# Start of the MoE block: early up-projection rounding, clearing of the spare hidden columns, activation-table preload and PE filler products

A Trainium2 kernel in raw Bass, reviewed for correctness before it was run.

## The reference

~~~python
import jax, jax.numpy as jnp
from jax import lax
import numpy as np
D_MODEL = 1024
BATCH = 1
SEQ = 256
DEPTH = 2
BLOCK = 128
EPS = 1e-6
ROPE_BASE = 10000.0
MLA_HEADS = 8
MLA_NOPE = 64
MLA_ROPE = 32
MLA_V = 64
MLA_Q_RANK = 384
MLA_KV_RANK = 256
RET_HEADS = 8
RET_DK = 64
RET_DV = 128
SWA_HEADS = 16
SWA_KV_HEADS = 2
SWA_DIM = 64
WINDOW = 128
SB_HEADS = 8
SB_DIM = 64
D_FF = 3584
N_EXPERTS = 8
TOP_K = 2
MOE_BLOCK = 256
AB_SPLITS = (MLA_Q_RANK, MLA_KV_RANK, MLA_ROPE, RET_HEADS * RET_DK, RET_HEADS * RET_DK, RET_HEADS * RET_DV, RET_HEADS * RET_DV)
AB_IN = sum(AB_SPLITS)
AB_MIX = MLA_HEADS * MLA_V + RET_HEADS * RET_DV
CD_SPLITS = (SWA_HEADS * SWA_DIM, SWA_KV_HEADS * SWA_DIM, SWA_KV_HEADS * SWA_DIM, SB_HEADS * SB_DIM, SB_HEADS * SB_DIM, SB_HEADS * SB_DIM)
CD_IN = sum(CD_SPLITS)
CD_MIX = SWA_HEADS * SWA_DIM + SB_HEADS * SB_DIM
kernel_name = "hybrid_mla_retention_swa_stickbreak_moe"
def _split(x, sizes):
    return jnp.split(x, [int(i) for i in np.cumsum(sizes)[:-1]], axis=-1)
def _rmsnorm(x, g):
    xf = x.astype(jnp.float32)
    y = xf * lax.rsqrt(jnp.mean(xf * xf, axis=-1, keepdims=True) + EPS)
    return (y * g.astype(jnp.float32)).astype(x.dtype)
def _rope(x, pos):
    half = x.shape[-1] // 2
    inv_freq = ROPE_BASE ** (-jnp.arange(half, dtype=jnp.float32) / half)
    ang = pos.astype(jnp.float32)[:, None] * inv_freq[None, :]
    cos = jnp.cos(ang)[:, None, :]
    sin = jnp.sin(ang)[:, None, :]
    xf = x.astype(jnp.float32)
    x1, x2 = xf[..., :half], xf[..., half:]
    return jnp.concatenate([x1 * cos - x2 * sin, x1 * sin + x2 * cos], axis=-1).astype(x.dtype)
def _to_blocks(t):
    B, S = t.shape[:2]
    return jnp.moveaxis(t.reshape((B, S // BLOCK, BLOCK) + t.shape[2:]), 1, 0)
def _from_blocks(t):
    t = jnp.moveaxis(t, 0, 1)
    return t.reshape((t.shape[0], t.shape[1] * t.shape[2]) + t.shape[3:])
def _causal_softmax_attention(q, k, v):
    S = q.shape[1]
    scale = q.shape[-1] ** -0.5
    kpos = jnp.arange(S)
    def block(args):
        qi, i = args
        s = jnp.einsum('bqhd,bkhd->bhqk', qi, k, preferred_element_type=jnp.float32) * scale
        qpos = i * BLOCK + jnp.arange(BLOCK)
        s = jnp.where(kpos[None, :] <= qpos[:, None], s, -jnp.inf)
        p = jax.nn.softmax(s, axis=-1)
        return jnp.einsum('bhqk,bkhd->bqhd', p.astype(v.dtype), v)
    return _from_blocks(lax.map(block, (_to_blocks(q), jnp.arange(S // BLOCK))))
def _retention(q, k, v):
    B, S, H, dk = q.shape
    dv = v.shape[-1]
    log_gamma = jnp.log1p(-(2.0 ** (-5.0 - jnp.arange(H, dtype=jnp.float32))))
    idx = jnp.arange(BLOCK, dtype=jnp.float32)
    rel = idx[:, None] - idx[None, :]
    decay_in = jnp.where(rel >= 0, jnp.exp(log_gamma[:, None, None] * jnp.maximum(rel, 0.0)), 0.0)
    q_decay = jnp.exp(log_gamma[:, None] * (idx + 1.0))
    k_decay = jnp.exp(log_gamma[:, None] * (BLOCK - 1.0 - idx))
    chunk_decay = jnp.exp(log_gamma * BLOCK)
    qc = _to_blocks(q.astype(jnp.float32))
    kc = _to_blocks(k.astype(jnp.float32)) * (dk ** -0.5)
    vc = _to_blocks(v.astype(jnp.float32))
    inner = jnp.einsum('nbqhd,nbkhd->nbhqk', qc, kc) * decay_in[None, None]
    out_inner = jnp.einsum('nbhqk,nbkhv->nbqhv', inner, vc)
    kv_chunk = jnp.einsum('nbkhd,hk,nbkhv->nbhdv', kc, k_decay, vc)
    def step(state, kv):
        return state * chunk_decay[None, :, None, None] + kv, state
    _, prev = lax.scan(step, jnp.zeros((B, H, dk, dv), jnp.float32), kv_chunk)
    out_cross = jnp.einsum('nbqhd,hq,nbhdv->nbqhv', qc, q_decay, prev)
    return _from_blocks(out_inner + out_cross)
def _head_groupnorm(y, g):
    B, S, H, dv = y.shape
    mu = jnp.mean(y, axis=-1, keepdims=True)
    var = jnp.mean(jnp.square(y - mu), axis=-1, keepdims=True)
    yn = (y - mu) * lax.rsqrt(var + EPS)
    return yn.reshape(B, S, H * dv) * g.astype(jnp.float32)
def _mixer_mla_retention(h, w_in, q_norm, w_uq, kv_norm, w_ukv, ret_gn, w_out):
    B, S, _ = h.shape
    pos = jnp.arange(S)
    q_lat, kv_lat, k_rope, rq, rk, rv, rg = _split(h @ w_in, AB_SPLITS)
    qh = (_rmsnorm(q_lat, q_norm) @ w_uq).reshape(B, S, MLA_HEADS, MLA_NOPE + MLA_ROPE)
    kvh = (_rmsnorm(kv_lat, kv_norm) @ w_ukv).reshape(B, S, MLA_HEADS, MLA_NOPE + MLA_V)
    q = jnp.concatenate([qh[..., :MLA_NOPE], _rope(qh[..., MLA_NOPE:], pos)], axis=-1)
    k_pe = jnp.broadcast_to(_rope(k_rope[:, :, None, :], pos), (B, S, MLA_HEADS, MLA_ROPE))
    k = jnp.concatenate([kvh[..., :MLA_NOPE], k_pe], axis=-1)
    mla = _causal_softmax_attention(q, k, kvh[..., MLA_NOPE:]).reshape(B, S, MLA_HEADS * MLA_V)
    ret = _retention(_rope(rq.reshape(B, S, RET_HEADS, RET_DK), pos),
                     _rope(rk.reshape(B, S, RET_HEADS, RET_DK), pos),
                     rv.reshape(B, S, RET_HEADS, RET_DV))
    ret = jax.nn.silu(rg.astype(jnp.float32)) * _head_groupnorm(ret, ret_gn)
    mixed = jnp.concatenate([mla, ret.astype(h.dtype)], axis=-1)
    return mixed @ w_out
def _alibi_slopes(n):
    return 2.0 ** (-8.0 * jnp.arange(1, n + 1, dtype=jnp.float32) / n)
def _sliding_window_sink_attention(q, k, v, sinks):
    B, S, HQ, d = q.shape
    HKV = k.shape[2]
    G = HQ // HKV
    nb = S // WINDOW
    scale = d ** -0.5
    def band(t):
        tb = t.reshape(B, nb, WINDOW, HKV, d)
        prev = jnp.pad(tb, ((0, 0), (1, 0), (0, 0), (0, 0), (0, 0)))[:, :-1]
        return jnp.moveaxis(jnp.concatenate([prev, tb], axis=2), 1, 0)
    qb = jnp.moveaxis(q.reshape(B, nb, WINDOW, HKV, G, d), 1, 0)
    slopes = _alibi_slopes(HQ).reshape(HKV, G)[:, :, None, None]
    sink = sinks.astype(jnp.float32).reshape(HKV, G)[None, :, :, None, None]
    dist = jnp.arange(WINDOW)[:, None] + WINDOW - jnp.arange(2 * WINDOW)[None, :]
    in_window = (dist >= 0) & (dist < WINDOW)
    dist_f = dist.astype(jnp.float32)
    def block(args):
        qi, ki, vi, i = args
        s = jnp.einsum('bqhgd,bkhd->bhgqk', qi, ki, preferred_element_type=jnp.float32) * scale - slopes * dist_f
        valid = in_window & (((i - 1) * WINDOW + jnp.arange(2 * WINDOW)) >= 0)[None, :]
        s = jnp.where(valid, s, -jnp.inf)
        m = jnp.maximum(jnp.max(s, axis=-1, keepdims=True), sink)
        p = jnp.exp(s - m)
        p = p / (jnp.sum(p, axis=-1, keepdims=True) + jnp.exp(sink - m))
        return jnp.einsum('bhgqk,bkhd->bqhgd', p.astype(vi.dtype), vi)
    out = lax.map(block, (qb, band(k), band(v), jnp.arange(nb)))
    return jnp.moveaxis(out, 0, 1).reshape(B, S, HQ * d)
def _stick_breaking_attention(q, k, v):
    S = q.shape[1]
    scale = q.shape[-1] ** -0.5
    kpos = jnp.arange(S)
    def block(args):
        qi, i = args
        z = jnp.einsum('bqhd,bkhd->bhqk', qi, k, preferred_element_type=jnp.float32) * scale
        qpos = i * BLOCK + jnp.arange(BLOCK)
        before = kpos[None, :] < qpos[:, None]
        log_keep = jnp.where(before, jax.nn.log_sigmoid(-z), 0.0)
        log_after = lax.cumsum(log_keep, axis=3, reverse=True) - log_keep
        a = jnp.where(before, jnp.exp(jax.nn.log_sigmoid(z) + log_after), 0.0)
        return jnp.einsum('bhqk,bkhd->bqhd', a.astype(v.dtype), v)
    return _from_blocks(lax.map(block, (_to_blocks(q), jnp.arange(S // BLOCK))))
def _mixer_swa_stickbreak(h, w_in, sinks, w_out):
    B, S, _ = h.shape
    sq, sk, sv, bq, bk, bv = _split(h @ w_in, CD_SPLITS)
    swa = _sliding_window_sink_attention(sq.reshape(B, S, SWA_HEADS, SWA_DIM),
                                         sk.reshape(B, S, SWA_KV_HEADS, SWA_DIM),
                                         sv.reshape(B, S, SWA_KV_HEADS, SWA_DIM), sinks)
    sb = _stick_breaking_attention(bq.reshape(B, S, SB_HEADS, SB_DIM),
                                   bk.reshape(B, S, SB_HEADS, SB_DIM),
                                   bv.reshape(B, S, SB_HEADS, SB_DIM)).reshape(B, S, SB_HEADS * SB_DIM)
    return jnp.concatenate([swa, sb], axis=-1) @ w_out
def _swiglu(h, w_gate, w_up, w_down):
    return (jax.nn.silu(h @ w_gate) * (h @ w_up)) @ w_down
def _moe(h, router, w_gate, w_up, w_down):
    B, S, D = h.shape
    T = B * S
    TK = T * TOP_K
    xf = h.reshape(T, D)
    logits = (xf @ router).astype(jnp.float32)
    top_logits, top_idx = lax.top_k(logits, TOP_K)
    gates = jax.nn.softmax(top_logits, axis=-1)
    expert = top_idx.reshape(-1).astype(jnp.int32)
    token = jnp.repeat(jnp.arange(T, dtype=jnp.int32), TOP_K)
    gate = gates.reshape(-1)
    order = jnp.argsort(expert)
    se, st, sg = expert[order], token[order], gate[order]
    counts = jnp.zeros((N_EXPERTS,), jnp.int32).at[expert].add(1)
    padded = ((counts + MOE_BLOCK - 1) // MOE_BLOCK) * MOE_BLOCK
    pad_end = jnp.cumsum(padded)
    pad_start = pad_end - padded
    grp_start = jnp.cumsum(counts) - counts
    dest = pad_start[se] + (jnp.arange(TK, dtype=jnp.int32) - grp_start[se])
    cap = -(-TK // MOE_BLOCK) * MOE_BLOCK + N_EXPERTS * MOE_BLOCK
    nblk = cap // MOE_BLOCK
    buf_tok = jnp.zeros((cap,), jnp.int32).at[dest].set(st)
    buf_gate = jnp.zeros((cap,), jnp.float32).at[dest].set(sg)
    blk_start = jnp.arange(nblk, dtype=jnp.int32) * MOE_BLOCK
    blk_exp = jnp.minimum(jnp.searchsorted(pad_end, blk_start, side='right'), N_EXPERTS - 1)
    xg = xf[buf_tok].reshape(nblk, MOE_BLOCK, D)
    def expert_block(args):
        xb, e = args
        return (jax.nn.silu(xb @ w_gate[e]) * (xb @ w_up[e])) @ w_down[e]
    yg = lax.map(expert_block, (xg, blk_exp)).reshape(cap, D)
    out = jnp.zeros((T, D), h.dtype).at[buf_tok].add((yg * buf_gate[:, None]).astype(h.dtype))
    return out.reshape(B, S, D)
def setup_inputs(seed: int = 0) -> dict:
    key = jax.random.key(seed)
    ks = iter(jax.random.split(key, 32))
    NE = (DEPTH + 1) // 2
    NO = DEPTH // 2
    def w(shape, fan_in):
        return jax.random.normal(next(ks), shape, jnp.float32) * (fan_in ** -0.5)
    def gain(shape):
        return 1.0 + 0.02 * jax.random.normal(next(ks), shape, jnp.float32)
    return {
        'x': jax.random.normal(next(ks), (BATCH, SEQ, D_MODEL), jnp.float32),
        'ab_norm': gain((NE, D_MODEL)),
        'ab_w_in': w((NE, D_MODEL, AB_IN), D_MODEL),
        'mla_q_norm': gain((NE, MLA_Q_RANK)),
        'mla_w_uq': w((NE, MLA_Q_RANK, MLA_HEADS * (MLA_NOPE + MLA_ROPE)), MLA_Q_RANK),
        'mla_kv_norm': gain((NE, MLA_KV_RANK)),
        'mla_w_ukv': w((NE, MLA_KV_RANK, MLA_HEADS * (MLA_NOPE + MLA_V)), MLA_KV_RANK),
        'ret_gn': gain((NE, RET_HEADS * RET_DV)),
        'ab_w_out': w((NE, AB_MIX, D_MODEL), AB_MIX),
        'ffn_norm': gain((NE, D_MODEL)),
        'ffn_w_gate': w((NE, D_MODEL, D_FF), D_MODEL),
        'ffn_w_up': w((NE, D_MODEL, D_FF), D_MODEL),
        'ffn_w_down': w((NE, D_FF, D_MODEL), D_FF),
        'cd_norm': gain((NO, D_MODEL)),
        'cd_w_in': w((NO, D_MODEL, CD_IN), D_MODEL),
        'swa_sinks': 0.5 * jax.random.normal(next(ks), (NO, SWA_HEADS), jnp.float32),
        'cd_w_out': w((NO, CD_MIX, D_MODEL), CD_MIX),
        'moe_norm': gain((NO, D_MODEL)),
        'moe_router': w((NO, D_MODEL, N_EXPERTS), D_MODEL),
        'moe_w_gate': w((NO, N_EXPERTS, D_MODEL, D_FF), D_MODEL),
        'moe_w_up': w((NO, N_EXPERTS, D_MODEL, D_FF), D_MODEL),
        'moe_w_down': w((NO, N_EXPERTS, D_FF, D_MODEL), D_FF),
        'final_norm': gain((D_MODEL,)),
    }
def reference(x, ab_norm, ab_w_in, mla_q_norm, mla_w_uq, mla_kv_norm, mla_w_ukv, ret_gn, ab_w_out,
              ffn_norm, ffn_w_gate, ffn_w_up, ffn_w_down, cd_norm, cd_w_in, swa_sinks, cd_w_out,
              moe_norm, moe_router, moe_w_gate, moe_w_up, moe_w_down, final_norm):
    h = x
    for layer in range(DEPTH):
        i = layer // 2
        if layer % 2 == 0:
            h = h + _mixer_mla_retention(_rmsnorm(h, ab_norm[i]), ab_w_in[i], mla_q_norm[i], mla_w_uq[i],
                                         mla_kv_norm[i], mla_w_ukv[i], ret_gn[i], ab_w_out[i])
            h = h + _swiglu(_rmsnorm(h, ffn_norm[i]), ffn_w_gate[i], ffn_w_up[i], ffn_w_down[i])
        else:
            h = h + _mixer_swa_stickbreak(_rmsnorm(h, cd_norm[i]), cd_w_in[i], swa_sinks[i], cd_w_out[i])
            h = h + _moe(_rmsnorm(h, moe_norm[i]), moe_router[i], moe_w_gate[i], moe_w_up[i], moe_w_down[i])
    return _rmsnorm(h, final_norm)
_drawn_inputs = setup_inputs
def setup_inputs(seed=0):
    import zlib
    import numpy as np
    out = dict(_drawn_inputs(seed))
    spreads = {}
    factors = {'mla_q_norm': 8.0,
     'mla_kv_norm': 3.275,
     'ret_gn': 3.955,
     'cd_norm': 3.147,
     'swa_sinks': 26.665,
     'final_norm': 7.989,
     'ffn_norm': 3.0,
     'moe_norm': 4.513}
    for name, (base, spread) in spreads.items():
        noise = np.random.default_rng([zlib.crc32(name.encode()), seed]).standard_normal(out[name].shape)
        drawn = base * np.exp(spread * noise) if base else spread * noise
        out[name] = __import__('jax').numpy.asarray(drawn.astype(out[name].dtype))
    for name, factor in factors.items():
        out[name] = (out[name] * factor).astype(out[name].dtype)
    return out
~~~

## The kernel before

This version passed the check below.

Parts that the change does not touch are left out, as marked.

~~~python
from contextlib import ExitStack
import concourse.bass as bass
from concourse import mybir
F32 = mybir.dt.float32
F32R = mybir.dt.float32r
I32 = mybir.dt.int32
U32 = mybir.dt.uint32
ALU = mybir.AluOpType
ACT = mybir.ActivationFunctionType
AX = mybir.AxisListType.X
P = 128
TB = 2
D = 1024
KD = D // P
EPS = 1e-6
MASKED = -1e30
Q_RANK, KV_RANK, ROPE = 384, 256, 32
RET_H, RET_DK, RET_DV = 8, 64, 128
AB_IN = 3744
A_KV, A_KR, A_RQK, A_RV, A_RG = 384, 640, 672, 1696, 2720
MLA_H, MLA_D, NOPE = 8, 96, 64
CD_IN = 2816
SWA_H, SWA_KV, HD = 16, 2, 64
C_SK, C_SV, C_BQ, C_BK, C_BV = 1024, 1152, 1280, 1792, 2304
SB_H = 8
MIX = 1536
KM = MIX // P
FF = 3584
FC = 512
NFC = FF // FC
NE = 8
CAP = 128
PLACES = 96
PARTS = 3
AB_UNITS = 32
UNIT = 1024
NBUF = 4
SLOT = 2048
SLOT_BYTES = SLOT * 4
U_AB_IN = 0
U_AB_OUT = U_AB_IN + AB_UNITS
U_FFN = U_AB_OUT + KM
U_CD_IN = U_FFN + 12 * NFC
CD_UNITS = 22
U_CD_OUT = U_CD_IN + CD_UNITS
U_MOE = U_CD_OUT + KM
MOE_SLOTS = 14
# ... lines 48 to 52 left out
CONST_WIDTHS = dict(
# ... lines 54 to 60 left out
NCONST = _at
FIRST_CONST = CONST_AT["incl"]
def trunk(nc, x, consts, decay_t, ab_w_in, w_uq, w_ukv, ab_w_out, f_gate, f_up, f_down,
          cd_w_in, cd_w_out, router, m_gate, m_up, m_down, moe_gain, final_gain, out):
    with ExitStack() as ctx:
# ... lines 66 to 68 left out
        H_AT, XN_AT, XT_AT, SPLIT_AT = 0, 8192, 16384, 32768
        RING_AT = SPLIT_AT + 32768
        CONST_BYTES = 4 * NCONST
        CONST_OFF = RING_AT + 7 * SLOT_BYTES
        ROW = 256
        ARENA = (base + CONST_OFF + CONST_BYTES + 1024 + ROW - 1) // ROW * ROW - base
        SMALL = ARENA - 1024
        RINGB_AT = (229344 - 7 * SLOT_BYTES) // ROW * ROW - base
# ... lines 77 to 165 left out
        h_rows = nc.dram_tensor("h_rows", (256 + CAP, D), F32).ap()
        xn_rows = nc.dram_tensor("xn_rows", (256, D), F32).ap()
# ... lines 168 to 172 left out
        PRE_HI_AT = (CONST_OFF + 4 * (CONST_AT["cos_m"] + 40), ARENA, ARENA + 4096, XN_AT)
# ... lines 174 to 187 left out
        pb = [ctx.enter_context(nc.psum_tensor(f"bank{i}", [P, 512], F32))[:, :] for i in range(8)]
        def sem(name):
            return ctx.enter_context(nc.semaphore(name))
# ... lines 191 to 261 left out
        def mm3(out_, a_hi, a_lo, b_hi, b_lo, first, last, **kw):
            nc.tensor.matmul(out_, a_hi, b_hi, start=first, stop=False, **kw)
            nc.tensor.matmul(out_, a_hi, b_lo, start=False, stop=False, **kw)
            return nc.tensor.matmul(out_, a_lo, b_hi, start=False, stop=last, **kw)
        def hi_unit(act, src, buf, width, full, unit):
            act.wait_ge(*full)
            act.wait_ge(unit_used, unit + 1)
            nc.scalar.activation(w_hi[:, buf, 0:width], src, ACT.Copy).then_inc(hi_ready, 1)
        def lo_unit(dve, src, buf, width, unit):
            dve.wait_ge(hi_ready, unit + 1)
            nc.vector.tensor_tensor(w_lo[:, buf, 0:width], src, f32(w_hi[:, buf, 0:width]),
                                    ALU.subtract).then_inc(split_ready, 1)
        def sums_of_squares(act, use, by_block):
# ... lines 275 to 279 left out
            act.wait_ge(sq_done, 2 * use + 2)
            nc.scalar.activation(rms, ss, ACT.Sqrt, bias=const("eps", 0, 1), scale=1.0 / D).then_inc(rms_done, 1)
        def inverse_rms(dve, use):
            dve.wait_ge(rms_done, use + 1)
            nc.vector.reciprocal(rstd, rms).then_inc(rstd_done, 1)
        def turned_act(act, use, gain, dst, ks=range(KD)):
            for k in ks:
                act.wait_ge(xT_banked, 4 * use + k // 2 + 1)
                nc.scalar.activation(dst[:, k, :], norm_bank(use, k), ACT.Copy,
                                     scale=const(gain, k, k + 1)).then_inc(xT_hi_done, 1)
        def turned_dve(dve, use, gain, ks=range(KD)):
            for k in ks:
# ... lines 292 to 318 left out
        AB_CHUNKS = ((A_KV, 288), (0, 384), (A_RQK, 512), (A_RQK + 512, 512), (A_RV, 512), (A_RV + 512, 512),
                     (A_RG, 512), (A_RG + 512, 512))
        L0_UNITS = AB_UNITS + KM
        OUT_SLOTS, OUT_LOADED = (6, 0, 1, 2, 3, 6), (2, 5, 5, 5, 5, 3)
        MLA_S, MLA_PT, MLA_V, RT_BANK = 4, 5, 6, 7
        R_BANK = (7, 7, 7, 6, 7, 6, 7, 6)
        RET_AT = {24: (0,), 25: (1,), 26: (2, 3), 27: (4, 5), 28: (6, 7)}
        RET_V_AT = {26: (0,), 27: (1, 2), 28: (3,), 29: (4, 5), 30: (6, 7)}
        RT_AT = {16: 0, 18: 1, 20: 2, 22: 3}
# ... lines 328 to 361 left out
        def l0_act(act):
# ... lines 363 to 371 left out
            def latent_rms(src, width, at):
# ... lines 373 to 377 left out
                nc.scalar.activation(rs4[:, at:at + 2], ss4[:, at:at + 2], ACT.Sqrt, bias=const("eps", 0, 1),
                                     scale=1.0 / width).then_inc(lat_rms, 1)
            def keys_values(tb):
                act.wait_ge(qkv_banked, tb + 1)
# ... lines 382 to 391 left out
            def queries(tb):
# ... lines 393 to 398 left out
                ins.then_inc(qh_done, 1)
            def heads_turned(dst, banked, done, scale, part):
                act.wait_ge(banked, part + 1)
                for b in range(2):
# ... lines 403 to 423 left out
            def mixed_hi(k):
# ... lines 425 to 430 left out
                nc.scalar.activation(mixT_part(k, mla_hi, ret_hi), mixT_bank(k), ACT.Copy,
                                     scale=const("g_mix", k, k + 1)).then_inc(mixT_hi_done, 1)
            def deviations(g):
                act.wait_ge(gn_var, g + 1)
# ... lines 435 to 811 left out
        CD_CHUNKS = ((C_SK, 256), (0, 512), (512, 512), (C_BQ, 512), (C_BK, 512), (C_BV, 512))
        CHUNK_END = (2, 6, 10, 14, 18, 22)
        L1_UNITS = CD_UNITS + KM
        S_BANKS, SWA_BANK, SB_BANK, Z_BANKS = (4, 5), 7, 6, (0, 1)
        T_BANKS = (4, 5, 6, 0, 1, 2, 3, 0, 1)
        T_BLOCKS = (8, 0, 2, 4, 6, 10, 12, 14, 16)
# ... lines 818 to 823 left out
        CD_SLOTS = [count_load(s) for s in (6, 0, 1, 2, 3, 4, 5, 6, 0, 1, 2)]
# ... lines 825 to 856 left out
        Z_AT = {20: 0, 23: 2, 25: 4, 27: 6}
        LN_AT = {21: 0, 24: 2, 26: 4, 28: 6}
        LOG_AT = {22: 0, 24: 2, 26: 4, 28: 6}
        WEIGHTS_AT = {23: 0, 25: 2, 27: 4, 29: 6}
        WEIGH_AT = {24: 0, 26: 2, 28: 4, 30: 6}
# ... lines 862 to 869 left out
        def l1_act(act):
            def evac(c):
# ... lines 872 to 883 left out
                ins.then_inc(cd_evac, 1)
            def cT_out(r, scale):
                act.wait_ge(cT_banked, r + 1)
                b = T_BLOCKS[r]
                nc.scalar.activation(cT[:, b:b + 2, :].rearrange("p b t -> p (b t)"), pb[T_BANKS[r]], ACT.Copy,
                                     scale=scale).then_inc(cT_act, 1)
            def exponentials(i):
                n = MLA_H + i
# ... lines 892 to 975 left out
        def l1_dve(dve):
# ... lines 977 to 1065 left out
            for n in range(1, 4):
                dve.wait_ge(hi_ready, U_MOE + n + 1)
                nc.vector.tensor_tensor(pre_lo[n], pre_src(n), f32(pre_hi[n]), ALU.subtract).then_inc(
                    split_ready, 2 if n == 1 else 1)
# ... lines 1070 to 1245 left out
        F_SLOT = dict(g=0, u=2, d=4)
        F_BEFORE = dict(g=5, u=5, d=1)
# ... lines 1248 to 1263 left out
        def f_hi(act, kind, c, first, units=range(4)):
            for u in units:
# ... lines 1266 to 1272 left out
                act.wait_ge(unit_used, first + u + 1)
                nc.scalar.activation(f_split(w_hi, u), f_block(kind, u), ACT.Copy).then_inc(hi_ready, 1)
        def f_lo(dve, kind, first, units=range(4)):
            for u in units:
                if kind == "d":
                    lo_unit(dve, f_src(kind, u // 2, u % 2), u, UNIT, first + u)
                    continue
                dve.wait_ge(hi_ready, first + u + 1)
                nc.vector.tensor_tensor(f_split(w_lo, u), f_block(kind, u), f32(f_split(w_hi, u)),
                                        ALU.subtract).then_inc(split_ready, 1)
# ... lines 1283 to 1316 left out
        G_LAST = U_FFN + 8 + 12 * (NFC - 2)
        def f_down_pe(pe, first, start, stop, fT_hi=fT_hi, fT_lo=fT_lo):
            for t in range(4):
                pe.wait_ge(split_ready, first + t + 1)
                for tb in range(TB):
                    for n in range(2):
                        w, tk = slice(n * 512, n * 512 + 512), slice(tb * P, tb * P + P)
                        ins = mm3(pb[4 + 2 * tb + n], fT_hi[:, t, tk], fT_lo[:, t, tk], w_hi[:, t, w],
                                  w_lo[:, t, w], start and t == 0, stop and t == 3, skip_group_check=True)
                ins.then_inc(unit_used, 1)
        def f_down_last(pe, first):
            for n in range(2):
                for t in range(4):
                    if n == 0:
                        pe.wait_ge(split_ready, first + t + 1)
                    for tb in range(TB):
                        w, tk = slice(n * 512, n * 512 + 512), slice(tb * P, tb * P + P)
                        ins = mm3(pb[4 + 2 * tb + n], fT_last_hi[:, t, tk], fT_last_lo[:, t, tk], w_hi[:, t, w],
                                  w_lo[:, t, w], False, t == 3, skip_group_check=True)
                    if n:
# ... lines 1337 to 1341 left out
        def f_silu_act(act, c, j):
            act.wait_ge(f_gated, 4 * c + (j + 1))
            nc.scalar.activation(fg[:, j, :], fg[:, j, :], ACT.Silu).then_inc(f_silu, 1)
        def f_gate_part(act, c, j, unit):
            act.wait_ge(unit_used, unit + (1 + NBUF))
# ... lines 1347 to 1401 left out
        def f_diag_dve(dve):
            inverse_rms(dve, 1)
            dve.wait_ge(rstd_done, 2)
            for tb in range(TB):
                nc.vector.tensor_scalar(f_diag[:, tb, :], const("ident"), rstd[:, tb:tb + 1], None,
                                        ALU.mult).then_inc(f_diag_done, 1)
        def f_rows_dve(dve):
# ... lines 1409 to 1479 left out
        UPE = 2 * len(plan)
        SC_BANKS = (6, 7, 2, 3)
        m_slot = [(m + 7) % MOE_SLOTS for m in range(len(plan))]
        M_BEFORE = [loaded[s] for s in range(MOE_SLOTS)]
        def m_loaded(m, q):
            s = m_slot[m]
            return slot_full[s], 16 * (3 * q + (M_BEFORE[s] + m // MOE_SLOTS + 1))
        def m_done(m, q):
            return split_ready, UPE * q + (U_MOE + 2 * m + 2)
        def m_used(kind, c, q):
            return unit_used, UPE * q + (U_MOE + 4 * items.index((kind, c)) + 4 + NBUF)
        def m_load(sp, m, e):
            kind, c, half = plan[m]
# ... lines 1493 to 1527 left out
        def m_units(item):
            n0 = 4 * items.index(item)
            return [(n // 2, n % 2, n, (U_MOE + n) % NBUF) for n in range(n0, n0 + 4)]
        def m_hi(act, item, q, units=slice(0, 4)):
            for m, u, n, buf in m_units(item)[units]:
                hi_unit(act, m_src(m, u), buf, UNIT, m_loaded(m, q), UPE * q + (U_MOE + n))
        def m_lo(dve, item, q, units=slice(0, 4)):
            for m, u, n, buf in m_units(item)[units]:
                lo_unit(dve, m_src(m, u), buf, UNIT, UPE * q + (U_MOE + n))
        LAST = NFC - 1
        def gather_act(act, r, q):
# ... lines 1539 to 1553 left out
        def turn_rows(pe, r):
            for kk in range(4):
                k = 4 * r + kk
                ins = nc.tensor.transpose(pb[2 + r][:, kk * P:kk * P + P], xe_rows[:, k * P:k * P + P],
                                          const("ident"))
            ins.then_inc(gather_banked, 1)
        def one(e):
            return slice(e, e + 1) if isinstance(e, int) else bass.ds(e, 1)
        def prepare_pick(dve, e, part):
            for tb in range(TB):
                nc.vector.tensor_scalar(pick_r[:, tb, :], const("iota", PLACES * part + 1, PLACES * part + CAP + 1),
                                        posm[:, one(e), tb], None, ALU.is_equal).then_inc(pick_done, 1)
        def rows_pe(pe, q):
            pe.wait_ge(pick_done, 2 * q + 2)
            for tb in range(TB):
                ins = nc.tensor.matmul(pb[7][:, 0:NE + 1], pick[:, tb, :], tok_gate[:, tb, :], start=tb == 0,
                                       stop=tb == 1)
            ins.then_inc(rows_banked, 1)
        def rows_dve(dve, e, q, part):
            dve.wait_ge(rows_banked, q + 1)
            found = pb[7][:, 0:1]
            nc.vector.tensor_scalar(spare_row, found, 0.0, const("spare"), ALU.is_equal, ALU.mult).then_inc(spare_done, 1)
            nc.vector.tensor_scalar(row_from, found, -1.0, 0.0, ALU.add, ALU.max)
            nc.vector.tensor_copy(gate_next, pb[7][:, one(e + 1)])
            dve.wait_ge(spare_done, q + 1)
            nc.vector.scalar_tensor_tensor(out=row_next, in0=found, scalar=-1.0, in1=spare_row, op0=ALU.add,
                                           op1=ALU.add).then_inc(rows_done, 1)
        def moe_gp(gp, part):
            q0 = NE * part
            if part:
                gp.wait_ge(sc_done, 4 * part + 4)
            else:
                gp.wait_ge(h_done, 4 * 3)
            gp.dma_start(h_rows[0:256, :].rearrange("(b p) d -> p b d", p=P), h).then_inc(h_out, 16)
            if not part:
                gp.wait_ge(rows_scaled, TB)
                gp.dma_start(xn_rows.rearrange("(b p) d -> p b d", p=P), xn).then_inc(xn_out, 16)
            for q in range(q0, q0 + NE - 1):
                gp.wait_ge(rows_done, q + 2)
                gp.wait_ge(gather_banked, 2 * q + 2)
                gp.wait_ge(xn_out, 16)
                gp.indirect_dma_start(out=xe_rows, out_offset=None, in_=xn_rows,
                                      in_offset=bass.IndirectOffsetOnAxis(ap=row_from, axis=0)).then_inc(rows_in, 16)
                gp.wait_ge(row_ready, q + 1)
                gp.wait_ge(y_scaled, 2 * q + 4)
                gp.wait_ge(h_out, 16 * (part + 1))
                gp.indirect_dma_start(out=h_rows, out_offset=bass.IndirectOffsetOnAxis(ap=row_to, axis=0),
                                      in_=y_rows, in_offset=None, compute_op=ALU.add).then_inc(added, 16)
                gp.wait_ge(added, 16 * (q - part + 1))
                gp.sem_inc(row_free, 1)
            most = fullest(gp, part)
            gp.dma_start(h, h_rows[0:256, :].rearrange("(b p) d -> p b d", p=P)).then_inc(h_back, 16)
            gp.wait_ge(h_back, 16 * (part + 1))
            return most
        def moe_act(act, part):
            def silu_(c, q):
                act.wait_ge(*m_used("g", c, q))
                act.wait_ge(h_banked, 7 * q + max(c, 1))
                nc.scalar.activation(eh[c % 2], pb[2 * (c % 2)][0:PLACES], ACT.Silu).then_inc(e_silu, 1)
            def turned(c, q):
                act.wait_ge(h_banked, 7 * q + (c + 2))
                if c >= 2:
                    act.wait_ge(*m_used("d", c - 2, q))
                else:
                    act.wait_ge(unit_used, UPE * q + (U_MOE + NBUF))
                nc.scalar.activation(hT_hi[c % 2][:, :, 0:PLACES], pb[6][:, 0:4 * PLACES].rearrange("p (j t) -> p j t", j=4),
                                     ACT.Copy).then_inc(hT_done, 1)
            def spare_zero():
                for t in hT_hi + hT_lo:
                    nc.scalar.activation(t[:, :, PLACES:P], const("ident").rearrange("p (j t) -> p j t", j=4), ACT.Copy,
                                         scale=0.0).then_inc(zero_set, 1)
            def outputs(q, last):
                act.wait_ge(row_ready, q + 1)
                for n in range(2):
                    if last and n == 0:
                        act.wait_ge(y_left, part + 1)
                    else:
                        act.wait_ge(*m_used("d", LAST, q))
                    dst = y_hi if last else y_rows
                    nc.scalar.activation(dst[:, n * 512:n * 512 + 512], pb[4 + n][0:PLACES], ACT.Copy,
                                         scale=place_gate).then_inc(y_scaled, 1)
            def expert(e, q, last):
                for c in range(1, NFC):
                    m_hi(act, ("g", c), q)
                    m_hi(act, ("u", c), q)
                    turned(c - 1, q)
                    silu_(c, q)
                    m_hi(act, ("d", c - 1), q)
                m_hi(act, ("d", LAST), q, slice(0, 2))
                turned(LAST, q)
                m_hi(act, ("d", LAST), q, slice(2, 4))
                if last:
                    outputs(q, True)
                    return
                for r in range(2):
                    gather_act(act, r, q + 1)
                m_hi(act, ("g", 0), q + 1, slice(0, 3))
                outputs(q, False)
                m_hi(act, ("g", 0), q + 1, slice(3, 4))
                m_hi(act, ("u", 0), q + 1)
                silu_(0, q + 1)
            q0 = NE * part
            if part:
                m_hi(act, ("g", 0), q0)
                for r in range(2):
                    gather_act(act, r, q0)
            if part:
                m_hi(act, ("u", 0), q0)
            else:
                act.wait_ge(first_banked, 2)
                for n in range(2, 4):
                    m, src, buf = early_up(n)
                    act.wait_ge(*m_loaded(m, 0))
                    nc.scalar.activation(w_hi[:, buf, :], src, ACT.Copy).then_inc(hi_ready, 1)
            silu_(0, q0)
            if not part:
                spare_zero()
            with act.Fori(0, NE - 1) as e:
                expert(e, e + q0, False)
            most = fullest(act, part)
            expert(NE - 1, q0 + NE - 1, True)
            if part:
                act.wait_ge(sc_done, 4 * part + 8)
            return most
        def moe_dve(dve, part):
            def product(c, q):
                dve.wait_ge(*m_used("u", c, q))
                dve.wait_ge(e_silu, 7 * q + (c + 1))
                nc.vector.tensor_tensor(eh[c % 2], eh[c % 2], pb[2 * (c % 2) + 1][0:PLACES], ALU.mult).then_inc(e_prod, 1)
            def rest(c, q):
                dve.wait_ge(hT_done, 7 * q + (c + 1))
                nc.vector.tensor_tensor(hT_lo[c % 2][:, :, 0:PLACES],
                                        pb[6][:, 0:4 * PLACES].rearrange("p (j t) -> p j t", j=4),
                                        f32(hT_hi[c % 2][:, :, 0:PLACES]), ALU.subtract).then_inc(hT_lo_done, 1)
            def outputs_rest(q):
                for n in range(2):
                    w = slice(n * 512, n * 512 + 512)
                    dve.wait_ge(y_scaled, 2 * q + (n + 3))
                    nc.vector.scalar_tensor_tensor(out=y_lo[:, w], in0=pb[4 + n][0:PLACES], scalar=place_gate,
                                                   in1=f32(y_hi[:, w]), op0=ALU.mult,
                                                   op1=ALU.subtract).then_inc(y_done, 1)
            def add():
                dve.wait_ge(h_back, 16 * (part + 1))
                for s in range(4):
# ... lines 1698 to 1700 left out
            def expert(e, q, last):
                for c in range(1, NFC):
# ... lines 1703 to 1710 left out
                    if c == 1:
                        if last:
                            dve.wait_ge(pgt_banked, part + 1)
                            nc.vector.tensor_scalar(pickT.rearrange("p b t -> p (b t)"), pb[7][0:PLACES, 0:256], 0.0, None,
                                                    ALU.is_gt).then_inc(pickT_done, 1)
                        else:
                            prepare_pick(dve, e + 1, part)
                    if c == 2:
                        dve.wait_ge(row_free, q + (1 - part))
                        nc.vector.tensor_copy(place_gate, gate_next[0:PLACES])
                        nc.vector.tensor_copy(row_to, row_next[0:PLACES]).then_inc(row_ready, 1)
                    if c == 3 and not last:
                        dve.wait_ge(row_ready, q + 1)
                        rows_dve(dve, e + 1, q + 1, part)
# ... lines 1725 to 1745 left out
            else:
                gates(dve)
                m_lo(dve, ("u", 0), 0, slice(2, 3))
                dve.wait_ge(unit_used, U_MOE + 4 + NBUF)
                rows_scale(dve, 0)
                m_lo(dve, ("u", 0), 0, slice(3, 4))
# ... lines 1752 to 1759 left out
        def moe_pe(pe, part):
            def gate_up(kind, c, q, units=slice(0, 4)):
                bank = pb[2 * (c % 2) + (kind == "u")]
                for m, u, n, buf in m_units((kind, c))[units]:
                    pe.wait_ge(split_ready, UPE * q + (U_MOE + n + 1))
                    for kk in range(2):
                        k = 4 * plan[m][2] + 2 * u + kk
                        w = slice(kk * 512, kk * 512 + 512)
                        ins = mm3(bank, xe_hi[:, k, :], xe_lo[:, k, :], w_hi[:, buf, w], w_lo[:, buf, w],
                                  k == 0, k == KD - 1)
                    ins.then_inc(unit_used, 1)
            def turn(c, q):
# ... lines 1772 to 1774 left out
                for j in range(4):
                    ins = nc.tensor.transpose(pb[6][:, j * PLACES:j * PLACES + PLACES], eh[c % 2][:, j * P:j * P + P],
                                              const("ident")[0:PLACES, 0:PLACES])
                ins.then_inc(h_banked, 1)
            def down(c, q, units=slice(0, 4)):
                pe.wait_ge(hT_lo_done, 7 * q + (c + 1))
                if c == 0:
                    pe.wait_ge(zero_set, 4)
                    pe.wait_ge(y_scaled, 2 * q + 2)
                for m, u, n, buf in m_units(("d", c))[units]:
                    t = 2 * plan[m][2] + u
                    pe.wait_ge(split_ready, UPE * q + (U_MOE + n + 1))
                    for nn in range(2):
                        w = slice(nn * 512, nn * 512 + 512)
                        ins = mm3(pb[4 + nn], hT_hi[c % 2][:, t, :], hT_lo[c % 2][:, t, :], w_hi[:, buf, w],
                                  w_lo[:, buf, w], c == 0 and t == 0, c == LAST and t == 3)
                    ins.then_inc(unit_used, 1)
            def down_last(q):
                pe.wait_ge(hT_lo_done, 7 * q + (LAST + 1))
                units = m_units(("d", LAST))
                for t, nn in ((0, 0), (0, 1), (1, 0), (1, 1), (2, 0), (3, 0), (2, 1), (3, 1)):
                    m, u, n, buf = units[t]
                    w = slice(nn * 512, nn * 512 + 512)
                    if nn == 0:
                        pe.wait_ge(split_ready, UPE * q + (U_MOE + n + 1))
                    ins = mm3(pb[4 + nn], hT_hi[LAST % 2][:, t, :], hT_lo[LAST % 2][:, t, :], w_hi[:, buf, w],
                              w_lo[:, buf, w], False, t == 3)
                    if (t, nn) == (3, 0):
                        ins.then_inc(y_left, 1)
# ... lines 1804 to 1814 left out
            def expert(q, last):
                for c in range(1, NFC):
# ... lines 1817 to 1819 left out
                    if c == 1 and last:
                        pe.wait_ge(rows_done, q + 1)
                        pe.wait_ge(pick_done, 2 * q + 2)
                        for tb in range(TB):
                            ins = nc.tensor.transpose(pb[7][0:PLACES, tb * P:tb * P + P], pick[:, tb, 0:PLACES], const("ident"))
                        ins.then_inc(pgt_banked, 1)
                    if c == 2 and not last:
                        pe.wait_ge(rows_done, q + 1)
                        rows_pe(pe, q + 1)
# ... lines 1829 to 1874 left out
        def route_pe(pe):
# ... lines 1876 to 1883 left out
                                               router_sb[:, k, :], start=(k, tb) == (0, 0), stop=k == KD - 1,
                                               skip_group_check=True)
                return ins
            def turn_right(tb):
                pe.wait_ge(h_done, 11 + tb)
                for k in range(4, KD):
                    ins = nc.tensor.transpose(norm_bank(3, k)[:, tb * P:tb * P + P], h[:, tb, k * P:k * P + P],
                                              const("ident"))
                    if tb and k % 2:
                        ins.then_inc(xT_banked, 1)
            def unread_products(n):
                for _ in range(n):
                    nc.tensor.matmul(pb[0][:, 0:256], ones_r, exact_r, start=True, stop=True)
            pe.wait_ge(router_in, 16)
            turn_right(0)
            logits(range(2))
            turn_right(1)
            logits(range(2, KD)).then_inc(logits_banked, 1)
            pe.wait_ge(exact_set, 2)
            unread_products(9)
            pe.wait_ge(sel_done, 1)
            nc.tensor.matmul(pb[5][:, 0:16], strict_r, sel_r, start=True, stop=False, skip_group_check=True)
            for a in (8, 16):
                nc.tensor.matmul(pb[5][:, a:a + 8], ones_r, sel_r[:, 0:NE], start=False, stop=False,
                                 skip_group_check=True)
            nc.tensor.matmul(pb[5][:, 16:24], ones_r, sel_r[:, NE:2 * NE], start=False, stop=True,
                             skip_group_check=True).then_inc(pos_banked, 1)
            unread_products(6)
        def first_bank(j):
            return pb[(2, 3, 1, 6)[j]][:, 0:256]
        def first_pe(pe):
            pe.wait_ge(pick_done, 2)
            pe.wait_ge(rstd_done, 4)
            for tb in range(TB):
                ins = nc.tensor.matmul(pb[0][:, 0:1], pick[:, tb, :], rstd[:, tb:tb + 1], start=tb == 0, stop=tb == 1)
            ins.then_inc(rstd_banked, 1)
            for r in range(2):
                w = slice(512 * r, 512 * r + 512)
                for tb in range(TB):
                    pe.wait_ge(h_lo_done, 2 * tb + r + 1)
                    nc.tensor.matmul(pb[6 + r], pick_r[:, tb, :], h_hi[:, tb, w], start=tb == 0, stop=False)
                    ins = nc.tensor.matmul(pb[6 + r], pick_r[:, tb, :], h_lo[:, tb, w], start=False, stop=tb == 1)
                ins.then_inc(first_banked, 1)
            for k in range(KD):
                if k % 4 == 0:
                    pe.wait_ge(first_scaled, k // 4 + 1)
                ins = nc.tensor.transpose(first_bank(k // 2)[:, (k % 2) * P:(k % 2) * P + P],
                                          first_rows[:, k * P:k * P + P], const("ident"))
                if k % 2:
                    ins.then_inc(first_turned, 1)
            for n in range(4):
                pe.wait_ge(first_lo, n + 1)
                pe.wait_ge(early_lo_done, 1)
                pe.wait_ge(split_ready, U_MOE + n + 1)
                for kk in range(2):
                    k, w = 2 * n + kk, slice(kk * 512, kk * 512 + 512)
                    ins = mm3(pb[0], xe_hi[:, k, :], xe_lo[:, k, :], pre_hi[n][:, w], pre_lo[n][:, w], k == 0,
                              k == KD - 1)
                ins.then_inc(unit_used, 1)
        def early_up(n):
            m, u, _, buf = m_units(("u", 0))[n]
            return m, m_src(m, u), buf
        def route_act(act):
            for n in range(1, 4):
                act.wait_ge(unit_used, U_CD_OUT + 8 + NBUF)
                act.wait_ge(slot_full[7 + n // 2], 16 * (M_BEFORE[7 + n // 2] + 1))
                nc.scalar.activation(pre_hi[n], pre_src(n), ACT.Copy).then_inc(hi_ready, 2 if n == 1 else 1)
            nc.scalar.preload_act_table(ACT.Sqrt)
            act.wait_ge(z_banked, SB_H)
            for dst, name in ((strict_r, "strict"), (ones_r, "ones")):
# ... lines 1954 to 1957 left out
                act.wait_ge(sq_done, 6 + tb)
                nc.scalar.activation(unread, h[:, tb, :], ACT.Square, accum_out=ss[:, tb:tb + 1]).then_inc(sq_done, 1)
            def rounded(tb, w):
                act.wait_ge(unit_used, U_CD_OUT + 11 + tb + NBUF)
                nc.scalar.activation(h_hi[:, tb, w], h[:, tb, w], ACT.Copy).then_inc(h_hi_done, 1)
            square_sums(0)
            rounded(0, slice(0, D))
            rounded(1, slice(0, 512))
            act.wait_ge(h_done, 12)
            rounded(1, slice(512, D))
            for k in (6, 7):
                act.wait_ge(xT_banked, 12 + k // 2 + 1)
                nc.scalar.activation(xT32[:, xT32_at[k], :], norm_bank(3, k), ACT.Copy,
                                     scale=const("g_moe", k, k + 1)).then_inc(x32_act, 1)
            square_sums(1)
            act.wait_ge(sq_done, 8)
            nc.scalar.activation(rms, ss, ACT.Sqrt, bias=const("eps", 0, 1), scale=1.0 / D).then_inc(rms_done, 1)
            for n in range(2):
                m, src, buf = early_up(n)
                act.wait_ge(*m_loaded(m, 0))
                act.wait_ge(unit_used, U_CD_OUT + 9 + n + NBUF)
                nc.scalar.activation(w_hi[:, buf, :], src, ACT.Copy).then_inc(hi_ready, 1)
            nc.scalar.preload_act_table(ACT.Exp)
            for j in range(4):
                act.wait_ge(first_turned, j + 1)
                nc.scalar.activation(xe_hi[:, 2 * j:2 * j + 2, :].rearrange("p k t -> p (k t)"),
                                     first_bank(j), ACT.Copy).then_inc(first_hi, 1)
            act.wait_ge(shifted, 1)
            nc.scalar.activation(ex, shf, ACT.Exp).then_inc(exp_logits, 1)
        def rows_scale(dve, tb):
            nc.vector.scalar_tensor_tensor(out=xn[:, tb, :], in0=h[:, tb, :], scalar=rstd[:, tb:tb + 1],
                                           in1=g_moe_row, op0=ALU.mult, op1=ALU.mult).then_inc(rows_scaled, 1)
        def early_lo(dve, n):
            _, src, buf = early_up(n)
            dve.wait_ge(hi_ready, U_MOE + 4 + n + 1)
            nc.vector.tensor_tensor(w_lo[:, buf, :], src, f32(w_hi[:, buf, :]), ALU.subtract).then_inc(split_ready, 1)
        def route_dve(dve):
            def rest(tb, r):
                w = slice(512 * r, 512 * r + 512)
                dve.wait_ge(h_hi_done, 1 if tb == 0 else 2 + r)
                nc.vector.tensor_tensor(h_lo[:, tb, w], h[:, tb, w], f32(h_hi[:, tb, w]),
                                        ALU.subtract).then_inc(h_lo_done, 1)
            rest(0, 0)
            x32_dve(dve, range(4, 6))
            rest(0, 1)
            rest(1, 0)
            dve.wait_ge(logits_banked, 1)
            vs(nc.vector.tensor_copy(lg, pb[4][:, 0:16]))
            vs.settle()
            l3 = lg.rearrange("p (t i) -> p t i", i=NE)
            for o, op in ((gt, ALU.is_gt), (eq, ALU.is_equal)):
                vs(nc.vector.tensor_tensor(o.rearrange("p (t j i) -> p t j i", t=TB, i=NE), bc(l3, NE, 2), bc(l3, NE, 3),
                                           op))
            vs.settle()
            vs(nc.vector.tensor_tensor(eq.rearrange("p (t n) -> p t n", t=TB), eq.rearrange("p (t n) -> p t n", t=TB),
                                       bc(const("lower8"), TB, 1), ALU.mult))
            vs.settle()
# ... lines 2015 to 2032 left out
            for r in range(2):
                w = slice(512 * r, 512 * r + 512)
                dve.wait_ge(first_banked, r + 1)
                nc.vector.scalar_tensor_tensor(out=first_rows[:, w], in0=pb[6 + r], scalar=place_rstd,
                                               in1=g_moe_row[:, w], op0=ALU.mult, op1=ALU.mult).then_inc(first_scaled, 1)
# ... lines 2038 to 2066 left out
        def overflow(eng, body, most):
            with eng.If(most > PLACES):
                for part in range(1, PARTS):
                    body(eng, part)
        def last_root(act, part):
            nc.scalar.preload_act_table(ACT.Sqrt)
            for tb in range(TB):
                act.wait_ge(sc_done, 4 * part + 7 + tb)
                nc.scalar.activation(squares, h[:, tb, :], ACT.Square, accum_out=ss[:, tb:tb + 1]).then_inc(sq_done, 1)
                act.wait_ge(sq_done, 8 + tb + 1)
                nc.scalar.activation(rms[:, tb:tb + 1], ss[:, tb:tb + 1], ACT.Sqrt, bias=const("eps", 0, 1),
                                     scale=1.0 / D).then_inc(rms_done, 1)
        def last_norm(dve):
            dve.wait_ge(gain_in, 16)
# ... lines 2081 to 2088 left out
        def _(sp):
# ... lines 2090 to 2171 left out
            for s, last in ((0, 11), (1, 12)):
                sp.wait_ge(split_ready, U_CD_OUT + last)
                m_load(sp, m_slot.index(s), 0)
            sp.wait_ge(unit_used, U_MOE + 4 + NBUF)
            sp.dma_start(fgain, final_gain).then_inc(gain_in, 16)
            overflow(sp, moe_sp, moe_sp(sp, 0))
# ... lines 2178 to 2182 left out
        def _(act):
            as_.eng = act
            act.sem_inc(gather_hi, 2)
            nc.scalar.preload_act_table(ACT.Sqrt)
            act.wait_ge(consts_in, 16)
            for d in range(3):
# ... lines 2189 to 2207 left out
            most = moe_act(act, 0)
            with act.If(most <= PLACES):
                last_root(act, 0)
            with act.Else():
# ... lines 2212 to 2214 left out
        @block.gpsimd
        def _(gp):
            overflow(gp, moe_gp, moe_gp(gp, 0))
        @block.tensor
        def _(pe):
# ... lines 2220 to 2301 left out
def kernel(**inputs):
# ... lines 2303 to 2324 left out
    for name, v in given.items():
        arrays[name + "_dram"] = v = np.ascontiguousarray(v)
        aps.append(nc.dram_tensor(name + "_dram", v.shape, mybir.dt.from_np(v.dtype), kind="ExternalInput").ap())
    out = nc.dram_tensor("out_dram", (1, 256, D), F32, kind="ExternalOutput").ap()
# ... lines 2329 to 2332 left out
~~~

## The change

The change shortens ScalarE's path into the first expert. The rounding of the last two early up units moves from `moe_act` into `route_act`, ahead of the wait for the shifted logits, and the Silu table is preloaded straight after the gating Exp. Clearing columns `PLACES:P` of the `hT_hi` and `hT_lo` tiles moves from four ScalarE copies to four GpSimd memsets, because GpSimd is idle then. One filler matmul is dropped from the routing stretch to suit the new timing.

~~~diff
--- before.py
+++ after.py
@@ -1587,8 +1587,11 @@
             gp.dma_start(h_rows[0:256, :].rearrange("(b p) d -> p b d", p=P), h).then_inc(h_out, 16)
             if not part:
                 gp.wait_ge(rows_scaled, TB)
                 gp.dma_start(xn_rows.rearrange("(b p) d -> p b d", p=P), xn).then_inc(xn_out, 16)
+                gp.wait_ge(unit_used, U_MOE + 4 + NBUF)
+                for t in hT_hi + hT_lo:
+                    nc.gpsimd.memset(f32(t[:, :, PLACES:P]), 0.0).then_inc(zero_set, 1)
             for q in range(q0, q0 + NE - 1):
                 gp.wait_ge(rows_done, q + 2)
                 gp.wait_ge(gather_banked, 2 * q + 2)
                 gp.wait_ge(xn_out, 16)
@@ -1617,12 +1620,8 @@
                 else:
                     act.wait_ge(unit_used, UPE * q + (U_MOE + NBUF))
                 nc.scalar.activation(hT_hi[c % 2][:, :, 0:PLACES], pb[6][:, 0:4 * PLACES].rearrange("p (j t) -> p j t", j=4),
                                      ACT.Copy).then_inc(hT_done, 1)
-            def spare_zero():
-                for t in hT_hi + hT_lo:
-                    nc.scalar.activation(t[:, :, PLACES:P], const("ident").rearrange("p (j t) -> p j t", j=4), ACT.Copy,
-                                         scale=0.0).then_inc(zero_set, 1)
             def outputs(q, last):
                 act.wait_ge(row_ready, q + 1)
                 for n in range(2):
                     if last and n == 0:
@@ -1658,17 +1657,9 @@
                 for r in range(2):
                     gather_act(act, r, q0)
             if part:
                 m_hi(act, ("u", 0), q0)
-            else:
-                act.wait_ge(first_banked, 2)
-                for n in range(2, 4):
-                    m, src, buf = early_up(n)
-                    act.wait_ge(*m_loaded(m, 0))
-                    nc.scalar.activation(w_hi[:, buf, :], src, ACT.Copy).then_inc(hi_ready, 1)
             silu_(0, q0)
-            if not part:
-                spare_zero()
             with act.Fori(0, NE - 1) as e:
                 expert(e, e + q0, False)
             most = fullest(act, part)
             expert(NE - 1, q0 + NE - 1, True)
@@ -1907,9 +1898,9 @@
                 nc.tensor.matmul(pb[5][:, a:a + 8], ones_r, sel_r[:, 0:NE], start=False, stop=False,
                                  skip_group_check=True)
             nc.tensor.matmul(pb[5][:, 16:24], ones_r, sel_r[:, NE:2 * NE], start=False, stop=True,
                              skip_group_check=True).then_inc(pos_banked, 1)
-            unread_products(6)
+            unread_products(5)
         def first_bank(j):
             return pb[(2, 3, 1, 6)[j]][:, 0:256]
         def first_pe(pe):
             pe.wait_ge(pick_done, 2)
@@ -1981,10 +1972,16 @@
             for j in range(4):
                 act.wait_ge(first_turned, j + 1)
                 nc.scalar.activation(xe_hi[:, 2 * j:2 * j + 2, :].rearrange("p k t -> p (k t)"),
                                      first_bank(j), ACT.Copy).then_inc(first_hi, 1)
+            act.wait_ge(first_banked, 2)
+            for n in range(2, 4):
+                m, src, buf = early_up(n)
+                act.wait_ge(*m_loaded(m, 0))
+                nc.scalar.activation(w_hi[:, buf, :], src, ACT.Copy).then_inc(hi_ready, 1)
             act.wait_ge(shifted, 1)
             nc.scalar.activation(ex, shf, ACT.Exp).then_inc(exp_logits, 1)
+            nc.scalar.preload_act_table(ACT.Silu)
         def rows_scale(dve, tb):
             nc.vector.scalar_tensor_tensor(out=xn[:, tb, :], in0=h[:, tb, :], scalar=rstd[:, tb:tb + 1],
                                            in1=g_moe_row, op0=ALU.mult, op1=ALU.mult).then_inc(rows_scaled, 1)
         def early_lo(dve, n):
~~~

## The check

The check is the build for the chip, then a run in the instruction-level simulator with its race detector on. The run must end, and the outputs must be finite and agree with the reference within bounds. The ways it can end:

A. it passes
B. a data race: two accesses to the same memory (SBUF, PSUM or DRAM) that nothing orders, a PSUM bank conflict among them
C. a semaphore race: a wait that different increments can meet, or an increment or clear that is not ordered with a wait and can change what the wait sees
D. deadlock or hang: instructions wait on each other for ever, whether the build finds the cycle, the simulator stops, or the run times out
E. NaN or inf turns up in an output or on the way
F. wrong values: finite, but they differ from the reference by more than the check allows
G. a read of memory that was never written or still holds another tile's data, or an access out of bounds
H. the build refuses the kernel: no space, an operand or instruction that the hardware rules do not allow, or a check of the builder such as low-precision accumulation
I. the chip stops the program with an error

## The review, before the run

**Early up units (`w_hi` buffers).** `U_MOE` is 162, so units `U_MOE+4..7` use buffers 2, 3, 0, 1. `early_up(2)` and `early_up(3)` therefore write buffers 0 and 1.
- The waits in `rounded` (`U_CD_OUT + 11 + tb + NBUF`, units 160 and 161) suggest that `h_hi` lives in these two buffers.
- The moved code keeps `act.wait_ge(first_banked, 2)`. PE raises that only after the products that read `h_hi` and `h_lo`, and those wait for all four `h_lo_done`. The reuse is ordered as before.
- `m_loaded(3, 0)` is slot 10. SP's visible later loads, for slots 0 and 1, are gated at `U_CD_OUT + 11` and `+ 12`, so the first slot-10 load should already be issued.

**`hi_ready` counts.** The order on ScalarE is unchanged: four pre units, early units 0 and 1, then 2 and 3. `m_lo(dve, ("u", 0), 0, slice(2, 3))` still waits for `U_MOE + 7` and meets the same increment. The four `xe_hi` copies between them count on `first_hi`.

**Deadlock on ScalarE.** The new position asks for `first_banked` 2 after `first_turned` 4, which PE raises later, so that wait is already met. Neither copy depends on `shifted`, on Exp or on DVE's gates. `exp_logits` comes a little later, and nothing before it needs it.

**`zero_set`.** Four memsets give 4, and PE waits `pe.wait_ge(zero_set, 4)` before `down` with c = 0. They sit under `if not part`, so later parts add none.
- GpSimd reaches them after `rows_scaled` 2 and `unit_used` `U_MOE + 4 + NBUF`. The latter is exactly the old `m_used("g", 0, 0)`.
- PE reaches those four gate units without help from GpSimd.
- `rows_scale(dve, 1)` is not shown, but it has to precede DVE's expert loop, so DVE need not wait for `down` first. No cycle appears.

**Earlier contents of the `hT` tiles.** The old clear relied on ScalarE's earlier wait for `unit_used`. GpSimd inherits PE through `unit_used`. It inherits ScalarE through DVE, since `m_lo` of unit 2 waits on `hi_ready` before `rows_scale(dve, 0)`. That covers the four pre units and the old scratch uses.

**Concurrent writes to one tile.** `turned(0, 0)` and `rest(0, 0)` write columns `0:PLACES` with no wait on `zero_set`, so they may overlap the memset in time. The byte ranges are 0:96 and 96:128 of each 128-column row, so they are disjoint. Only a detector that compares bounding ranges would complain.

**Operand rules.** The memset writes `f32(t[:, :, PLACES:P])`, a float32 view of tiles that matmuls read as float32r. Zero is the same in both formats, and `f32(hT_hi[...])` is already used on such slices as an input. The risk is a build rule that every producer of a float32r operand must itself write float32r. The copies of exact constants into `strict_r` and `ones_r` hint at such care. This line deserves the least trust.

**GpSimd access.** The tiles are in SBUF, so PSUM is not touched. The Trainium skill's "GPSIMD Engine Reference" says a write instruction completes once its data has landed, so `then_inc` on the memset is a sound signal.

**Table preload.** Exp is the last user of its table, and the copies that follow work under any set: the Trainium skill's "ScalarE: Activation LUTs" says copy is in every set. The last parts preload Sqrt again in `last_root`.

**Filler products.** `unread_products(5)` writes `pb[0]` and increments nothing. `first_pe` then overwrites that bank with `start=tb == 0`. No count depends on the number.

**Numerics.** The same values are rounded, the spare columns are still zero, and all of `hT` is written before `down` reads it.

Chances: A 63%, B 9%, C 2%, D 4%, E 1%, F 2%, G 2%, H 16%, I 1%.

Forecast: A.

## The result

The version passed the check. It also gave the right result on a Trainium2 chip.

## An earlier try

An earlier version of this change failed with a data race:

~~~text
RaceCondition: Single-core race (core 0)
WRITE(hT_hi0_127) without proper synchronization with prior op READ(pre_hi2_152) which is PE instruction #2721, but this WRITE is only synchronized with PE instructions through #2706.
Prior Instruction I-8224 :  PE Matmult out=[dt.float32@bank0_set:[[512, 128], [1, 512]]] in=[dt.float32r@pre_hi2_152_set:[[1024, 128], [1, 512]], dt.float32r@xe_lo_124_set+512:[[1024, 128], [1, 128]]] start_tensor_calc=False stop_tensor_calc=False tile_size=(128, 128) tile_position=(0, 0) 
Current Instruction I-2524 : ACT Activation out=[dt.float32r@hT_hi0_127_set+96:[[512, 128], [128, 4], [1, 32]]] in=[dt.float32@cst_63_set:[[2784, 128], [1, 128]], 0, 0, 0] func=ActivationFunctionType.Copy  update:S[zero_set]++1
~~~

From that version to this one:

~~~diff
--- before.py
+++ after.py
@@ -1582,18 +1582,21 @@
             q0 = NE * part
             if part:
                 gp.wait_ge(sc_done, 4 * part + 4)
             else:
                 gp.wait_ge(h_done, 4 * 3)
             gp.dma_start(h_rows[0:256, :].rearrange("(b p) d -> p b d", p=P), h).then_inc(h_out, 16)
             if not part:
                 gp.wait_ge(rows_scaled, TB)
                 gp.dma_start(xn_rows.rearrange("(b p) d -> p b d", p=P), xn).then_inc(xn_out, 16)
+                gp.wait_ge(unit_used, U_MOE + 4 + NBUF)
+                for t in hT_hi + hT_lo:
+                    nc.gpsimd.memset(f32(t[:, :, PLACES:P]), 0.0).then_inc(zero_set, 1)
             for q in range(q0, q0 + NE - 1):
                 gp.wait_ge(rows_done, q + 2)
                 gp.wait_ge(gather_banked, 2 * q + 2)
                 gp.wait_ge(xn_out, 16)
                 gp.indirect_dma_start(out=xe_rows, out_offset=None, in_=xn_rows,
                                       in_offset=bass.IndirectOffsetOnAxis(ap=row_from, axis=0)).then_inc(rows_in, 16)
                 gp.wait_ge(row_ready, q + 1)
                 gp.wait_ge(y_scaled, 2 * q + 4)
                 gp.wait_ge(h_out, 16 * (part + 1))
@@ -1612,22 +1615,18 @@
                 nc.scalar.activation(eh[c % 2], pb[2 * (c % 2)][0:PLACES], ACT.Silu).then_inc(e_silu, 1)
             def turned(c, q):
                 act.wait_ge(h_banked, 7 * q + (c + 2))
                 if c >= 2:
                     act.wait_ge(*m_used("d", c - 2, q))
                 else:
                     act.wait_ge(unit_used, UPE * q + (U_MOE + NBUF))
                 nc.scalar.activation(hT_hi[c % 2][:, :, 0:PLACES], pb[6][:, 0:4 * PLACES].rearrange("p (j t) -> p j t", j=4),
                                      ACT.Copy).then_inc(hT_done, 1)
-            def spare_zero():
-                for t in hT_hi + hT_lo:
-                    nc.scalar.activation(t[:, :, PLACES:P], const("ident").rearrange("p (j t) -> p j t", j=4), ACT.Copy,
-                                         scale=0.0).then_inc(zero_set, 1)
             def outputs(q, last):
                 act.wait_ge(row_ready, q + 1)
                 for n in range(2):
                     if last and n == 0:
                         act.wait_ge(y_left, part + 1)
                     else:
                         act.wait_ge(*m_used("d", LAST, q))
                     dst = y_hi if last else y_rows
                     nc.scalar.activation(dst[:, n * 512:n * 512 + 512], pb[4 + n][0:PLACES], ACT.Copy,
@@ -1653,20 +1652,18 @@
                 m_hi(act, ("u", 0), q + 1)
                 silu_(0, q + 1)
             q0 = NE * part
             if part:
                 m_hi(act, ("g", 0), q0)
                 for r in range(2):
                     gather_act(act, r, q0)
             if part:
                 m_hi(act, ("u", 0), q0)
-            else:
-                spare_zero()
             silu_(0, q0)
             with act.Fori(0, NE - 1) as e:
                 expert(e, e + q0, False)
             most = fullest(act, part)
             expert(NE - 1, q0 + NE - 1, True)
             if part:
                 act.wait_ge(sc_done, 4 * part + 8)
             return most
         def moe_dve(dve, part):
~~~

## Which parts matter

Each of these was run through the same check:

- the change without its part at lines 1591 to 1591 (from `for q in range(q0, q0 + NE - 1):`) of the kernel before: deadlocked ("DeadlockException: Deadlock detected! / simulate(): machine quiescent with 7 timeline(s) still parked — deadlock: /   core 0 I-14129: parked on SemWait { wait: SyncWait { sync_type: semaphore, id: 114, ant_name: Some("hi_ready"), wait_mode: sem_ge_reg, wait_value: None, wait_reg: Some("DVE_tmp_14126") }, receive_overhead_ns: 7 }")
- the change without its part at lines 1985 to 1987 (from `act.wait_ge(shifted, 1)`) of the kernel before: read memory that it had not written, or went out of bounds ("RuntimeError: Attempt to read data for sbuf tensor w_hi_53 (id: 10) accessed memory that's potentially conflicting with /   - h_hi_158 (line 68, ")

## Why

**Clearing the spare columns.** Columns `PLACES:P` of the `hT` tiles must be cleared after PE has finished with whatever shares their bytes, and before `down` reads them.
- The earlier try shows the first half. Its ScalarE write of `hT_hi0_127` at offset 96, four runs of 32, raced with a PE read of `pre_hi2_152`, so the two tensors overlap.
- The PE operand `xe_lo_124_set+512` is k = 4. In `first_pe` that is n = 2, kk = 0, the third product of `mm3`.
- Counting from the first gate product gives 6 + 6 + 3 = 15, and 2721 − 2706 = 15. This fits ScalarE being ordered only through the last transpose, by `act.wait_ge(first_turned, j + 1)`, if the numbers count transposes and products and leave out waits.

**The wait that was lost.** In the kernel before, `spare_zero()` stood after `silu_(0, q0)`, whose `m_used("g", 0, 0)` is `unit_used` at `U_MOE + 4 + NBUF`. The earlier try called it ahead of `silu_`, so that wait no longer covered it. The passing version states it on GpSimd: `gp.wait_ge(unit_used, U_MOE + 4 + NBUF)`. That value is met only after the last of the four gate units, so all reads of `pre_hi` are over. Leaving out that wait alone on GpSimd was not run.

**Clear before use.** In PE's order, `down` with c = 0 first meets `pe.wait_ge(zero_set, 4)` and raises `unit_used` afterwards. The four memsets are the only increments of `zero_set` printed, and they stand before GpSimd's loop over q.
- With that part left out, the run deadlocked. The printed timeline is a wait on `hi_ready` whose register is `DVE_tmp_14126`.
- The chain the code supports is this. PE waits for a `zero_set` that never comes, so `unit_used` stops. ScalarE waits in `hi_unit` for `unit_used`, ahead of its increment of `hi_ready`. DVE waits in `lo_unit` for `hi_ready`. The PE and ScalarE ends are inferred, since the message names one parked wait.
- In the passing version the memsets come after waits for `h_done`, `rows_scaled` and the gate units; no printed line puts any of these behind `down`, and the run ended.

**Disjoint writes.** `turned` and `rest` write columns 0 to 95 and the memsets write 96 to 127. Nothing printed orders the memsets with `turned(0, 0)` and `rest(0, 0)`, and the run passed with the race detector on. From c = 2, `turned` waits for `down` of c - 2, which for c = 2 is already behind `zero_set`.

**Rounding early up units 2 and 3.** These copies write `w_hi` buffers 0 and 1, since U_MOE = 162 and 168 % 4 = 0. The run without the `route_act` part failed on a read of `w_hi_53` conflicting with `h_hi_158`, so `h_hi` shares bytes with `w_hi`; that these are buffers 0 and 1 is read from the waits in `rounded`.
- `act.wait_ge(first_banked, 2)`, like the `first_turned` waits before it in the new place, keeps the overwrite behind the PE products that read `h_hi`.
- The copies also keep the `hi_ready` count. Without them ScalarE would have counted to U_MOE + 6. Its next copy, `("g", 1)` unit U_MOE + 8 into buffer 2, would raise it to U_MOE + 7. That would meet DVE's wait for unit U_MOE + 6 while buffer 0 still held `h_hi`. This fits the error, but the printed message names no reader.

**The f32 view.** The build accepted `nc.gpsimd.memset(f32(t[:, :, PLACES:P]), 0.0)`.

**Not settled.** The Silu preload was left out only together with the two copies, and the filler count of 5 was not varied. From the code, the filler products increment nothing and `first_pe` starts `pb[0]` afresh. Whether the inputs reached the overflow parts is not shown. Any gain in time is not shown.

## On a chip

This version also gave the right result on a Trainium2 chip, so for that run nothing is left open about the values; one correct run does not show how often other timings or the overflow parts were exercised. For table changes in general, the Trainium skill's "ScalarE: Activation LUTs" says that a function missing from the active set writes wrong results without a fault, which is normally prevented by a compiler pass that places the loads. The effect of the change on time rests on nothing shown.

## The review in hindsight

The forecast of A was right. The deciding step was on `zero_set`: GpSimd waits for `U_MOE + 4 + NBUF`, and "The latter is exactly the old `m_used("g", 0, 0)`". Together with "GpSimd inherits PE through `unit_used`", it names the ordering whose absence made the earlier try race.

The reading of `h_hi` as living in `w_hi` buffers 0 and 1, taken from the waits in `rounded`, is supported by the run that reported `h_hi_158`, which shows an overlap with `w_hi` without naming the buffers. The equality of the `hi_ready` counts was also checked, and in the run without those copies the missing increments fit the failure.

One real flaw is the ranking. It called the float32 memset view the line that "deserves the least trust" and gave H 16%. The kernel already reads float32 views of these tiles, though that does not settle a rule about writers, and the evidence offered for a builder rule was only a hint from `strict_r` and `ones_r`. The delicate point was the overlap of the `hT` tiles with earlier buffers, which the review settled in one short paragraph that mentions "the four pre units" without saying that PE's reads of `pre_hi` are what the `unit_used` wait protects.

## What to carry to other kernels

When a clear or copy moves to another engine or to an earlier place, list the waits that stood before it in the old order and find each one again: here the wait inside `silu_` had also protected the clear. Check what else lives in the same bytes, because a tile that looks fresh may still be read under another name. When an increment moves or disappears, count whether a later increment can meet the old wait, and whether a wait is left that nothing can meet.
